# MLP hidden-operand splits: part of the low-half subtractions in the weight and operand stream moved from the Vector engine to GpSimd

A Trainium2 kernel in Tile, reviewed for correctness before it was run.

## The reference

~~~python
import jax, jax.numpy as jnp
from jax import lax
import numpy as np
D_MODEL = 1024
BATCH = 1
SEQ = 1024
DEPTH = 2
CHUNK = 64
LEFT_CHUNKS = 8
BAND_CHUNKS = LEFT_CHUNKS + 1
N_HEADS = 16
HEAD_DIM = D_MODEL // N_HEADS
REL_CLIP = 128
LRU_WIDTH = ((4 * D_MODEL // 3 + 127) // 128) * 128
N_LRU_BLOCKS = 16
LRU_BLOCK = LRU_WIDTH // N_LRU_BLOCKS
LRU_C = 8.0
CONV_WIDTH = 4
D_FF = 4 * D_MODEL
N_A_LAYERS = DEPTH // 2
N_B_LAYERS = DEPTH - N_A_LAYERS
EPS = 1e-6
kernel_name = "yoco_rglru_chunk_relbias_trunk"
def rms_norm(x, g):
    xf = x.astype(jnp.float32)
    y = xf * lax.rsqrt(jnp.mean(xf * xf, axis=-1, keepdims=True) + EPS)
    return (y * g.astype(jnp.float32)).astype(x.dtype)
def modulate(x, shift, scale):
    return x * (1 + scale[:, None, :]) + shift[:, None, :]
def causal_depthwise_conv(x, w, b):
    y = lax.conv_general_dilated(
        x, w[:, None, :].astype(x.dtype), window_strides=(1,),
        padding=[(CONV_WIDTH - 1, 0)],
        dimension_numbers=("NWC", "WIO", "NWC"),
        feature_group_count=x.shape[-1])
    return y + b
def rg_lru(x, w_a, b_a, w_x, b_x, lam):
    bsz, s, w = x.shape
    xb = x.reshape(bsz, s, N_LRU_BLOCKS, LRU_BLOCK)
    r = jax.nn.sigmoid(jnp.einsum("bsnd,nde->bsne", xb, w_a).reshape(bsz, s, w) + b_a)
    i = jax.nn.sigmoid(jnp.einsum("bsnd,nde->bsne", xb, w_x).reshape(bsz, s, w) + b_x)
    log_a = (-LRU_C * r.astype(jnp.float32)) * jax.nn.softplus(-lam.astype(jnp.float32))
    a = jnp.exp(log_a)
    mult = jnp.sqrt(-jnp.expm1(2.0 * log_a))
    u = mult * (i * x).astype(jnp.float32)
    def combine(left, right):
        a_l, b_l = left
        a_r, b_r = right
        return a_r * a_l, a_r * b_l + b_r
    _, h = lax.associative_scan(combine, (a, u), axis=1)
    return h.astype(x.dtype)
def recurrent_mixer(hn, w_in, conv_w, conv_b, gate_a_w, gate_a_b, gate_x_w, gate_x_b, lam, w_out):
    z = hn @ w_in
    gate, xr = jnp.split(z, 2, axis=-1)
    xr = causal_depthwise_conv(xr, conv_w, conv_b)
    y = rg_lru(xr, gate_a_w, gate_a_b, gate_x_w, gate_x_b, lam)
    return (y * jax.nn.gelu(gate)) @ w_out
def shared_kv(h, c_act, kv_norm_g, kv_ada_w, kv_ada_b, kv_w, k_norm_g):
    bsz, s, _ = h.shape
    shift, scale = jnp.split(c_act @ kv_ada_w + kv_ada_b, 2, axis=-1)
    hn = modulate(rms_norm(h, kv_norm_g), shift, scale)
    k, v = jnp.split(hn @ kv_w, 2, axis=-1)
    k = rms_norm(k.reshape(bsz, s, N_HEADS, HEAD_DIM), k_norm_g)
    v = v.reshape(bsz, s, N_HEADS, HEAD_DIM)
    pad = ((0, 0), (LEFT_CHUNKS * CHUNK, 0), (0, 0), (0, 0))
    return jnp.pad(k, pad), jnp.pad(v, pad)
def chunk_attention(hn, w_q, q_norm_g, rel_bias, w_o, k_pad, v_pad):
    bsz, s, d = hn.shape
    n_chunks = s // CHUNK
    band = BAND_CHUNKS * CHUNK
    left = LEFT_CHUNKS * CHUNK
    q = rms_norm((hn @ w_q).reshape(bsz, s, N_HEADS, HEAD_DIM), q_norm_g)
    q_chunks = q.reshape(bsz, n_chunks, CHUNK, N_HEADS, HEAD_DIM).transpose(1, 0, 2, 3, 4)
    rel = jnp.arange(CHUNK)[:, None] - (jnp.arange(band)[None, :] - left)
    rel_idx = jnp.clip(rel, -REL_CLIP, REL_CLIP) + REL_CLIP
    bias = rel_bias[:, rel_idx].astype(jnp.float32)
    scale = HEAD_DIM ** -0.5
    def one_chunk(args):
        qc, ci = args
        start = ci * CHUNK
        kc = lax.dynamic_slice_in_dim(k_pad, start, band, axis=1)
        vc = lax.dynamic_slice_in_dim(v_pad, start, band, axis=1)
        sc = jnp.einsum("bqhd,bkhd->bhqk", qc, kc,
                        preferred_element_type=jnp.float32) * scale + bias
        valid = (start - left + jnp.arange(band)) >= 0
        sc = jnp.where(valid[None, None, None, :], sc, -1e30)
        p = jax.nn.softmax(sc, axis=-1).astype(vc.dtype)
        return jnp.einsum("bhqk,bkhd->bqhd", p, vc)
    out = lax.map(one_chunk, (q_chunks, jnp.arange(n_chunks)))
    out = out.transpose(1, 0, 2, 3, 4).reshape(bsz, s, d)
    return out @ w_o
def sqrelu_mlp(hn, w1, w2):
    return jnp.square(jax.nn.relu(hn @ w1)) @ w2
def setup_inputs(seed: int = 0) -> dict:
    key = jax.random.key(seed)
    ks = jax.random.split(key, 32)
    f32 = jnp.float32
    D, W = D_MODEL, LRU_WIDTH
    def nrm(k, shape, fan_in):
        return jax.random.normal(k, shape, f32) * (fan_in ** -0.5)
    u = jax.random.uniform(ks[10], (N_A_LAYERS, W), f32, 0.9, 0.999)
    a0 = u ** (1.0 / LRU_C)
    lru_lambda = jnp.log(a0) - jnp.log1p(-a0)
    return {
        "x": jax.random.normal(ks[0], (BATCH, SEQ, D), f32),
        "c": jax.random.normal(ks[1], (BATCH, D), f32),
        "ada_w": nrm(ks[2], (DEPTH, D, 6 * D), D),
        "ada_b": 0.02 * jax.random.normal(ks[3], (DEPTH, 6 * D), f32),
        "norm1_g": 1.0 + 0.05 * jax.random.normal(ks[4], (DEPTH, D), f32),
        "norm2_g": 1.0 + 0.05 * jax.random.normal(ks[5], (DEPTH, D), f32),
        "mlp_w1": nrm(ks[6], (DEPTH, D, D_FF), D),
        "mlp_w2": nrm(ks[7], (DEPTH, D_FF, D), D_FF),
        "lru_w_in": nrm(ks[8], (N_A_LAYERS, D, 2 * W), D),
        "lru_conv_w": nrm(ks[9], (N_A_LAYERS, CONV_WIDTH, W), CONV_WIDTH),
        "lru_conv_b": 0.02 * jax.random.normal(ks[11], (N_A_LAYERS, W), f32),
        "lru_gate_a_w": nrm(ks[12], (N_A_LAYERS, N_LRU_BLOCKS, LRU_BLOCK, LRU_BLOCK), LRU_BLOCK),
        "lru_gate_a_b": 0.02 * jax.random.normal(ks[13], (N_A_LAYERS, W), f32),
        "lru_gate_x_w": nrm(ks[14], (N_A_LAYERS, N_LRU_BLOCKS, LRU_BLOCK, LRU_BLOCK), LRU_BLOCK),
        "lru_gate_x_b": 0.02 * jax.random.normal(ks[15], (N_A_LAYERS, W), f32),
        "lru_lambda": lru_lambda,
        "lru_w_out": nrm(ks[16], (N_A_LAYERS, W, D), W),
        "kv_norm_g": 1.0 + 0.05 * jax.random.normal(ks[17], (D,), f32),
        "kv_ada_w": nrm(ks[18], (D, 2 * D), D),
        "kv_ada_b": 0.02 * jax.random.normal(ks[19], (2 * D,), f32),
        "kv_w": nrm(ks[20], (D, 2 * D), D),
        "k_norm_g": 1.0 + 0.05 * jax.random.normal(ks[21], (HEAD_DIM,), f32),
        "attn_w_q": nrm(ks[22], (N_B_LAYERS, D, D), D),
        "q_norm_g": 1.0 + 0.05 * jax.random.normal(ks[23], (N_B_LAYERS, HEAD_DIM), f32),
        "rel_bias": 0.5 * jax.random.normal(ks[24], (N_B_LAYERS, N_HEADS, 2 * REL_CLIP + 1), f32),
        "attn_w_o": nrm(ks[25], (N_B_LAYERS, D, D), D),
    }
def reference(x, c, ada_w, ada_b, norm1_g, norm2_g, mlp_w1, mlp_w2,
              lru_w_in, lru_conv_w, lru_conv_b, lru_gate_a_w, lru_gate_a_b,
              lru_gate_x_w, lru_gate_x_b, lru_lambda, lru_w_out,
              kv_norm_g, kv_ada_w, kv_ada_b, kv_w, k_norm_g,
              attn_w_q, q_norm_g, rel_bias, attn_w_o):
    c_act = jax.nn.silu(c)
    h = x
    k_pad = None
    v_pad = None
    for layer in range(DEPTH):
        mod = c_act @ ada_w[layer] + ada_b[layer]
        sh1, sc1, g1, sh2, sc2, g2 = jnp.split(mod, 6, axis=-1)
        hn = modulate(rms_norm(h, norm1_g[layer]), sh1, sc1)
        if layer < N_A_LAYERS:
            y = recurrent_mixer(hn, lru_w_in[layer], lru_conv_w[layer], lru_conv_b[layer],
                                lru_gate_a_w[layer], lru_gate_a_b[layer],
                                lru_gate_x_w[layer], lru_gate_x_b[layer],
                                lru_lambda[layer], lru_w_out[layer])
        else:
            j = layer - N_A_LAYERS
            y = chunk_attention(hn, attn_w_q[j], q_norm_g[j], rel_bias[j], attn_w_o[j],
                                k_pad, v_pad)
        h = h + g1[:, None, :] * y
        hn = modulate(rms_norm(h, norm2_g[layer]), sh2, sc2)
        h = h + g2[:, None, :] * sqrelu_mlp(hn, mlp_w1[layer], mlp_w2[layer])
        if layer == N_A_LAYERS - 1:
            k_pad, v_pad = shared_kv(h, c_act, kv_norm_g, kv_ada_w, kv_ada_b, kv_w, k_norm_g)
    return h
_drawn_inputs = setup_inputs
def setup_inputs(seed=0):
    import zlib
    import numpy as np
    out = dict(_drawn_inputs(seed))
    spreads = {}
    factors = {'lru_gate_a_b': 8.0,
     'lru_gate_x_b': 8.0,
     'kv_norm_g': 7.375,
     'kv_ada_b': 8.0,
     'k_norm_g': 8.0,
     'attn_w_q': 2.73,
     'q_norm_g': 8.0,
     'rel_bias': 5.07}
    for name, (base, spread) in spreads.items():
        noise = np.random.default_rng([zlib.crc32(name.encode()), seed]).standard_normal(out[name].shape)
        drawn = base * np.exp(spread * noise) if base else spread * noise
        out[name] = __import__('jax').numpy.asarray(drawn.astype(out[name].dtype))
    for name, factor in factors.items():
        out[name] = (out[name] * factor).astype(out[name].dtype)
    return out
~~~

## The kernel before

This version passed the check below.

Parts that the change does not touch are left out, as marked.

~~~python
from contextlib import ExitStack
import concourse.bass as bass
import concourse.tile as tile
from concourse import mybir
from concourse.masks import make_identity
from concourse._compat import with_exitstack
F32 = mybir.dt.float32
F32R = mybir.dt.float32r
AF = mybir.ActivationFunctionType
ALU = mybir.AluOpType
AX = mybir.AxisListType.X
S = 1024
D = 1024
KD = 8
W = 1408
NT = 11
BLK = 88
NH = 16
HD = 64
EPS = 1e-6
HALF = 512
BIG = 1e30
# ... lines 23 to 29 left out
_VEC = {}
# ... lines 31 to 37 left out
NVEC = _off
STEPS = range(16)
PROD = [(0, 0, "B11", 0, True), (0, 1, "T1", 1, True), (1, 0, "T2", 0, False),
        (1, 1, "B22", 1, False), (2, 1, "B21", 2, True), (2, 0, "T3", 0, False),
        (3, 0, "T4", 0, False)]
HID = ["B11", "T2", "T1", "B22", "B21", "T3", "T4", "B12"]
HLOADS = [("B11", "T1"), ("T2", "B22"), ("B21", "T3"), ("T4",)]
NAMES = [x[2] for x in PROD]
class Stream:
    def __init__(self, nc, slot, wh, ws):
        self.nc, self.slot, self.wh, self.ws, self.ns = nc, slot, wh, ws, 7
        self.items = []
        self.loaded = self.raw = self.ring = self.pos = self.now = 0
        self.queue = {"p": [], "w": [], "a": [], "u": []}
        self.live = {"w": 0, "a": 0, "u": 0}
        self.cap = {"w": 8, "a": 0, "u": 3}
        self.lag = {"p": 4, "w": 0, "a": 2, "u": 4}
        self.hold = None
        self.used = -1
        self.stop = ()
        self.timed = self.early = self.strict = False
        self.stored = set()
        self.los, self.jobs = [], []
    def item(self, loads, parts, to="w", rows=128, raw=True, after=None, use=None,
             dep=None):
        it = dict(loads=loads, parts=parts, to=to, rows=rows, raw=raw, after=after, use=use, dep=dep,
                  n=len(self.items), at=0, op=[], left=1 if use else len(parts), need=[],
                  cost=sum(1 if one else 2 for _, _, one in parts))
        self.items.append(it)
        self.queue[to].append(it)
        return it
    def add(self, src, n, use=None):
        if use is None:
            return self.item([(0, n, src)], [(0, n, False)], rows=src.shape[0])
        prev = self.items[-1] if self.items else None
        return self.item([(0, n, src)], [], to="u", after=prev, use=lambda t: use(t[:, :n]))
    def add_quad(self, a11, a12, a21, a22, n, eng):
        both = (0, 2 * n, False)
        its = [self.item([(0, n, a11)], [both]), self.item([], [both]),
               self.item([(n, n, a12)], [both]),
               self.item([(0, n, a21), (n, n, a22)], [(n, n, True)])]
        def sums():
            x0, x1, x2, x3 = (it["st"] for it in its)
            a, b = slice(0, n), slice(n, 2 * n)
            for out, in0, in1, op in ((x0[:, b], x3[:, a], x3[:, b], ALU.add),
                                      (x2[:, a], x3[:, a], x0[:, a], ALU.subtract),
                                      (x1[:, a], x2[:, a], x3[:, b], ALU.add),
                                      (x1[:, b], x2[:, b], x1[:, a], ALU.subtract)):
                eng.tensor_tensor(out=out, in0=in0, in1=in1, op=op)
        pre = dict(its[3], parts=[], use=lambda t: sums(), left=1, raw=None, need=[its[3]], at=0,
                   mine=eng is self.nc.vector)
        self.queue["p"].append(pre)
        for it in its:
            it["need"] = [pre]
        return its
    def interleave(self, n):
        q = self.queue["w"]
        a, b = q[-n : -n // 2], q[-n // 2 :]
        q[-n:] = [x for two in zip(a, b) for x in two]
    def load(self, most=None):
        while self.loaded < (len(self.items) if self.hold is None else self.hold):
            it = self.items[self.loaded]
            if most is not None and it["n"] >= most:
                return
            if it["dep"] is not None and it["dep"] not in self.stored:
                return
            if it["raw"]:
                if self.raw >= self.ns:
                    return
                self.raw += 1
            else:
                if self.live["u"] >= self.cap["u"]:
                    return
                self.live["u"] += 1
            it["ring"] = it["raw"] and self.ring < 7
            if it["ring"]:
                self.ring += 1
                st = self.ws.tile([128, 1024], F32, name=f"ws{it['n']}", tag="ws")
            else:
                st = self.slot()
            for o, n, src in it["loads"]:
                dst = st[: src.shape[0], o : o + n]
                if len(src.shape) == 3:
                    dst = dst.rearrange("p (a b) -> p a b", b=src.shape[2])
                self.nc.sync.dma_start(dst, src)
            it["st"], it["tick"] = st, self.now
            self.loaded += 1
    def ready(self, it, kind, most):
        if it["n"] >= self.loaded or (most is not None and it["n"] >= most):
            return False
        if any(x["left"] and x["raw"] is None for x in it["need"]):
            return False
        if self.timed:
            t = self.items[it["n"]]["tick"]
            if self.now < t + self.lag[kind]:
                return False
        elif it["after"] is not None and it["after"]["left"]:
            return False
        if it["use"]:
            return not self.timed or kind == "p" or self.used < self.now
        return self.live[it["to"]] + (1 if it["parts"][it["at"]][2] else 2) <= self.cap[it["to"]]
    def step(self, it):
        it["left"] -= 1
        if it["use"]:
            if it["raw"] is None and self.strict and it["mine"]:
                los, self.los = self.los, []
                for low in los:
                    low[2]()
            it["use"](it["need"][0]["st"] if it["raw"] is None else it["st"])
            self.used = self.now
            self.at(0 if self.early else 2, self.release, it)
        else:
            c0, n, one = it["parts"][it["at"]]
            rows, src = it["rows"], it["st"][: it["rows"], c0 : c0 + n]
            def tile(what):
                if it["to"] == "a":
                    return self.slot(F32R)
                return self.wh.tile([128, 1024], F32R, name=f"{what}{it['n']}", tag="wh")
            early, hi = self.early, tile("wh")
            hi, lo = (hi[:, 0:n], hi[:, n : 2 * n]) if one else (hi, tile("wl"))
            self.nc.scalar.activation(out=hi[:rows, :n], in_=src, func=AF.Copy)
            it["at"] += 1
            def low():
                self.nc.vector.tensor_tensor(
                    out=lo[:rows, :n], in0=src, in1=hi[:rows, :n].bitcast(F32), op=ALU.subtract)
                it["op"].append((hi, lo))
                it["hi"], it["lo"] = it["op"][0]
                if not early and len(it["op"]) == len(it["parts"]):
                    self.at(2, self.release, it)
            self.live[it["to"]] += 1 if one else 2
            if self.timed:
                self.los.append((self.now - 1, n / HALF, low))
            else:
                low()
            if early and not it["left"]:
                self.release(it)
    def release(self, it):
        if it["raw"]:
            self.raw -= 1
            self.ring -= it["ring"]
        elif it["raw"] is False:
            self.live["u"] -= 1
    def at(self, d, f, *a):
        if self.timed and d:
            self.jobs.append((self.now + d, f, a))
        else:
            f(*a)
    def run(self):
        while True:
            due = [x for x in self.jobs if x[0] <= self.now]
            if not due:
                return
            for x in due:
                self.jobs.remove(x)
                x[1](*x[2])
    def late(self, cost, low):
        if self.timed:
            self.los.append((self.now, cost, low))
        else:
            low()
    def flush(self, most=4):
        keep = []
        for low in self.los:
            if most <= 0 or low[0] == self.now:
                keep.append(low)
                continue
            most -= low[1]
            low[2]()
        self.los = keep
    def tick(self, most=4):
        self.run()
        self.flush(most)
        self.now += 1
        self.pump()
    def drain(self):
        while self.jobs or self.los:
            jobs, self.jobs = self.jobs, []
            for _, f, a in jobs:
                f(*a)
            los, self.los = self.los, []
            for low in los:
                low[2]()
    def pump(self, most=None):
        more = True
        while more:
            more = False
            self.load(most)
            for kind, q in self.queue.items():
                if q and kind not in self.stop and self.ready(q[0], kind, most):
                    more = True
                    self.step(q[0])
                    if not q[0]["left"]:
                        q.pop(0)
    def next(self):
        while self.items[self.pos]["to"] != "w":
            self.pos += 1
        it = self.items[self.pos]
        self.pos += 1
        assert self.timed or "hi" in it, "split not emitted"
        return it
    def free(self, to, n):
        self.live[to] -= n
        self.pump()
    def done(self, it):
        self.free(it["to"], it["cost"])
@with_exitstack
def trunk(ctx: ExitStack, tc: tile.TileContext, I, out, dbg=None, stop=None):
    nc = tc.nc
    V, A_, PE, G = nc.vector, nc.scalar, nc.tensor, nc.gpsimd
    cp = ctx.enter_context(tc.tile_pool(name="cp", bufs=1))
    ap_ = ctx.enter_context(tc.tile_pool(name="ap", bufs=38))
    whp = ctx.enter_context(tc.tile_pool(name="whp", bufs=8))
    wsp = ctx.enter_context(tc.tile_pool(name="wsp", bufs=7))
    pp = tc.tile_pool(name="pp", bufs=8, space=bass.MemoryType.PSUM)
    pools = {"b": pp.__enter__()}
    dp = ctx.enter_context(tc.tile_pool(name="dp", bufs=1, space=bass.MemoryType.DRAM))
    cnt = [0]
    def slot(dt=F32, tag="a", shape=(128, 1024)):
        cnt[0] += 1
        return ap_.tile(list(shape), dt, name=f"s{cnt[0]}", tag=tag)
    def bank(shape=(128, 512)):
        cnt[0] += 1
        return pools["b"].tile(list(shape), F32, name=f"b{cnt[0]}", tag="b")
    def hs(half):
        return slice(half * HALF, (half + 1) * HALF)
    def mm3(ps, ah, al, bh, bl, start, stop, more=False):
        PE.matmul(ps, ah, bh, start=start, stop=False, skip_group_check=more)
        PE.matmul(ps, ah, bl, start=False, stop=False, skip_group_check=more)
        return PE.matmul(ps, al, bh, start=False, stop=stop, skip_group_check=more).ins
    def split(src, hi, lo):
        A_.activation(out=hi, in_=src, func=AF.Copy)
        V.tensor_tensor(out=lo, in0=src, in1=hi.bitcast(F32), op=ALU.subtract)
    vec = cp.tile([128, NVEC], F32, name="vec")
    nc.scalar.dma_start(vec, I["vecs"])
    def vc(n, i=0, w=1):
        o = _VEC[n][0] + i
        return vec[:, o : o + w]
    ident = cp.tile([128, 128], F32, name="ident")
    make_identity(nc, ident)
    ones = cp.tile([128, 128], F32, name="ones")
    G.memset(ones, 1.0)
    cb = cp.tile([128, 1024], F32, name="cb")
    mods = [cp.tile([128, 48], F32, name=f"mod{l}") for l in range(2)]
    kvmod = cp.tile([128, 16], F32, name="kvmod")
    aa = cp.tile([128, 40], F32, name="aa")
    ws = Stream(nc, slot, whp, wsp)
    def ada_use(dst, bias, after=None):
        def use(t):
            V.tensor_tensor_reduce(out=t, in0=t, in1=cb, op0=ALU.mult, op1=ALU.add, scale=1.0,
                                   scalar=bias, accum_out=dst)
            if after is not None:
                after()
        return use
    def gain(i, mod, j, g, m, w):
        V.scalar_tensor_tensor(out=aa[:, i * 8 + m : i * 8 + m + w],
                               in0=mod[:, j * 8 + m : j * 8 + m + w], scalar=1.0, in1=g,
                               op0=ALU.add, op1=ALU.mult)
    def ada_items(src, dst, bias, j, row, gi=None, g=None):
        its = []
        for m in range(8):
            after = None
            if g is not None and m == 7:
                after = lambda: gain(gi, dst, j, vc(g, 0, 8), 0, 8)
            its.append((src[row + m], 1024,
                        ada_use(dst[:, j * 8 + m : j * 8 + m + 1], vc(bias, row + m), after)))
        return its
    ada = I["ada"]
    def part(l, j):
        gi, g = {1: (2 * l, f"n1g{l}"), 4: (2 * l + 1, f"n2g{l}")}.get(j, (None, None))
        return ada_items(ada[l], mods[l], f"ab{l}", j, j * 8, gi, g)
    rest = part(0, 2) + part(0, 4) + part(0, 3) + part(0, 5)
    def some(n):
        for _ in range(n):
            if rest:
                ws.add(*rest.pop(0))
    def gate_item(bs):
        for b in bs:
            if b % 4 == 0:
                ws.add(I["gates"][b // 4], 8 * BLK)
    def w_in(*us):
        for u in us:
            ws.add(I["w_in"][u], 1024)
    w_in(NT, NT + 1, 0, NT + 2, 1, NT + 3)
    gate_item(_done(0) + _done(1))
    w_in(2)
    gate_item(_done(2))
    w_in(3)
    for t in range(4, NT):
        w_in(NT + t)
        some({8: 3, 9: 2, 10: 3}.get(t, 0))
        gate_item(_done(t - 1))
        w_in(t)
    gate_item(_done(NT - 1))
    ygd = dp.tile([NT, 128, S], F32, name="ygd")
    ygits = []
    def yg_items(n):
        for _ in range(n):
            k = len(ygits)
            ygits.append(ws.item([(0, S, ygd[k])], [(0, HALF, True), (HALF, HALF, True)], to="a",
                                 dep=k))
    def w_out(c, j):
        kn = 4 if c else 3
        ws.add(I["w_out"][c * 4 + j][:, : kn * 256], kn * 256)
    for j in range(4):
        if j == 0:
            yg_items(3)
        w_out(0, j)
        if j == 0:
            yg_items(4)
        w_out(1, j)
        some(4)
    yg_items(4)
    for j in range(4):
        w_out(2, j)
    rest = rest[:8] + part(1, 1) + part(1, 0)
    rest += ada_items(I["kvada"], kvmod, "kvb", 1, 8, 4, "kvg")
    rest += ada_items(I["kvada"], kvmod, "kvb", 0, 0)
    rest += part(1, 2) + part(1, 4) + part(1, 3) + part(1, 5)
    hid = dp.tile([16, 128, 8, HALF], F32, name="hid")
    hitems = {}
    assert len(rest) == 72
    def ada_late(n):
        for _ in range(n):
            if rest:
                src, _n, use = rest.pop(0)
                ws.item([(0, 1024, src)], [], to="u", raw=False, use=use)
    def hid_item(l, what):
        (p, nm), n = what[0], len(what)
        v, p = p, p % 16
        if n == 1:
            src = hid[p][:, HID.index(nm) : HID.index(nm) + 1]
        elif what[1][0] == v:
            i, d = HID.index(nm), HID.index(what[1][1]) - HID.index(nm)
            src = hid[p][:, i : i + d + 1 : d]
        else:
            src = hid[p : p + 2, :, HID.index(nm)].rearrange("a p b -> p a b")
        it = ws.item([(0, n * HALF, src)], [(x * HALF, HALF, True) for x in range(n)], to="a")
        for x, w in enumerate(what):
            hitems[(l, *w)] = (it, x)
    def mlp_units(l):
        for f in range(4):
            ws.add(I["w1"][l][f], 1024)
        for q in range(2, 16):
            u, v = I["w1"][l][2 * q], I["w1"][l][2 * q + 1]
            ws.add_quad(u[:, :512], u[:, 512:], v[:, :512], v[:, 512:], 512, V)
            ada_late(0 if l or q in (2, 14, 15) else 2 if q == 3 else 4 if q < 9 else 3)
        ws.interleave(8)
        for s in STEPS[: 16 if l else 15]:
            def quad(s):
                c = slice(s * 128, s * 128 + 512)
                ws.add_quad(*(I["w2"][l][s % 4][x][:, c] for x in range(4)), 512,
                            G if s else V)
            if s == 0:
                for nm in NAMES:
                    hid_item(l, [(0, nm), (1, nm)])
                    hid_item(l, [(2, nm), (3, nm)])
                    if nm == "B11":
                        quad(0)
                    elif nm == "T3":
                        quad(1)
            elif s > 1:
                quad(s)
            if l or s < 14:
                if s < 15:
                    for nms in HLOADS:
                        hid_item(l, [(s + 4, nm) for nm in nms])
        if l == 0:
            for e in range(2):
                ws.add(I["w2t"][e], 1024)
            hid_item(l, [(18, "B11"), (18, "B12")])
            hid_item(l, [(18, "B22"), (18, "B21")])
            hid_item(l, [(16, "B12"), (17, "B12")])
            hid_item(l, [(15, "B12")])
    mlp_units(0)
    for g in range(2):
        for i in range(4):
            ws.add(I["wq"][g * 4 + i], 1024)
    for g in range(4):
        for i in range(4):
            ws.add(I["wkv"][g * 4 + i], 1024)
        some(8)
    some(99)
    ws.hold = len(ws.items)
    for m in range(8):
        ws.add(I["wo"][m], 1024)
    mlp_units(1)
    class Norm:
        def __init__(self, h, a, sh):
            self.h, self.a, self.sh = h, a, sh
            self.acc = None
            self.r = slot()
            self.hh, self.hl = [None] * KD, [None] * KD
        def sq(self, k, cols, lag=1):
            n = cols.stop - cols.start
            if self.acc is None:
                self.acc = slot()
            if k == 0:
                A_.activation(out=self.acc[:, cols], in_=self.h[k][:, cols], func=AF.Square)
            else:
                t = slot()
                A_.activation(out=t[:, :n], in_=self.h[k][:, cols], func=AF.Square)
                ws.at(lag, lambda: V.tensor_tensor(out=self.acc[:, cols], in0=self.acc[:, cols],
                                                   in1=t[:, :n], op=ALU.add))
        def mm(self, half, ps=None):
            ps = ps or bank()
            for j in range(4):
                o = half * HALF + j * 128
                PE.matmul(ps[:, j : j + 1], self.acc[:, o : o + 128], ones[:, 0:1], start=True,
                          stop=True)
            cnt[0] += 1
            q = cp.tile([128, 16], F32, name=f"q{cnt[0]}", tag="q", bufs=2)
            v, s, y, u = (q[:, 4 * i : 4 * i + 4] for i in range(4))
            V.tensor_scalar(out=v, in0=ps[:, 0:4], scalar1=1.0 / D, scalar2=EPS, op0=ALU.mult,
                            op1=ALU.add)
            rsqrt(v, s, y, u)
            dg = slot()
            d3 = dg[:, :HALF].rearrange("p (a b) -> p a b", a=4)
            self.last = V.tensor_tensor(out=d3, in0=ident.unsqueeze(1).broadcast_to([128, 4, 128]),
                            in1=y.unsqueeze(2).broadcast_to([128, 4, 128]), op=ALU.mult).ins
            self.dg = dg
        def bc(self, half, ps=None):
            ps = ps or bank()
            PE.matmul(ps, ones, self.dg[:, :HALF], start=True, stop=True)
            A_.activation(out=self.r[:, hs(half)], in_=ps, func=AF.Copy)
        def mod(self, half, ks):
            modulate(self, ks, half, self.h, self.r, self.a, self.sh)
    def modulate(N, ks, half, h, r, a, sh):
        ts = []
        for k in ks:
            if N.hh[k] is None:
                N.hh[k], N.hl[k] = slot(F32R), slot(F32R)
            ts.append(slot()[:, :HALF])
            V.scalar_tensor_tensor(out=ts[-1], in0=h[k][:, hs(half)], scalar=a[:, k : k + 1],
                                   in1=r[:, hs(half)], op0=ALU.mult, op1=ALU.mult)
        for k, t in zip(ks, ts):
            A_.activation(out=N.hh[k][:, hs(half)], in_=t, func=AF.Identity, bias=sh[:, k : k + 1])
        for k, t in zip(ks, ts):
            hi, lo = N.hh[k][:, hs(half)], N.hl[k][:, hs(half)]
            V.scalar_tensor_tensor(out=lo, in0=t, scalar=sh[:, k : k + 1], in1=hi.bitcast(F32),
                                   op0=ALU.add, op1=ALU.subtract)
    class NormS(Norm):
        def __init__(self, h, a, sh):
            super().__init__(h, a, sh)
            self.op = {}
            cnt[0] += 1
            self.dram = dp.tile([KD, 128, S], F32, name=f"hsp{cnt[0]}")
        def sq(self, k, cols, lag=1):
            nc.sync.dma_start(self.dram[k][:, cols], self.h[k][:, cols])
            super().sq(k, cols, lag)
        def mod(self, half, ks):
            ts = [self.h[k][:, hs(half)] for k in ks]
            for k, t in zip(ks, ts):
                V.scalar_tensor_tensor(out=t, in0=t, scalar=self.a[:, k : k + 1],
                                       in1=self.r[:, hs(half)], op0=ALU.mult, op1=ALU.mult)
            def parts():
                for k, t in zip(ks, ts):
                    A_.activation(out=t, in_=t, func=AF.Identity, bias=self.sh[:, k : k + 1])
                    self.part(t, f"B{1 + k // 4}{1 + half}", k % 4)
            ws.at(1, parts)
        def part(self, src, name, k):
            o = slot(F32R)
            hi, lo = o[:, :HALF], o[:, HALF:]
            A_.activation(out=hi, in_=src, func=AF.Copy)
            def low():
                V.tensor_tensor(out=lo, in0=src, in1=hi.bitcast(F32), op=ALU.subtract)
                self.op[name, k] = (hi, lo)
            ws.late(1, low)
        def sums(self, k):
# ... lines 506 to 508 left out
            for out, in0, in1 in ((y[:, b], x[:, b], y[:, b]), (x[:, b], x[:, b], x[:, a]),
                                  (x[:, a], x[:, a], y[:, b]), (y[:, a], y[:, a], x[:, a])):
                V.tensor_tensor(out=out, in0=in0, in1=in1, op=ALU.subtract)
            for src, nm in ((x[:, b], "T1"), (x[:, a], "T2"), (y[:, b], "T3"), (y[:, a], "T4")):
                ws.at(1, self.part, src, nm, k)
    def rsqrt(v, s, y, u):
        A_.activation(out=s, in_=v, func=AF.Sqrt)
# ... lines 516 to 527 left out
    class Quads:
        def __init__(self):
            self.late = None
        def product(self, x, its, bk, n, mov, read, after):
            w, e, nm, b, new = PROD[x]
            it = its[w]
            for k in range(n):
                c = slice((e * n + k) * 128, (e * n + k) * 128 + 128)
                mh, ml = mov[nm, k]
                mm3(bk[b], it["hi"][:, c], it["lo"][:, c], mh, ml, new and k == 0, k == n - 1,
                    True)
            read(x, bk[b])
# ... lines 540 to 545 left out
        def end(self):
            if self.late is not None:
                late, self.late = self.late, None
                self.product(6, *late)
# ... lines 550 to 556 left out
        def pair(self, *two):
            two = [(a[0], [bank(), bank(), None], *a[1:]) for a in two]
            for x in (0, 2, 4):
                for n, a in enumerate(two):
# ... lines 561 to 563 left out
                    self.product(x + 1, *a)
                    if x == 0 and n == 0:
                        self.end()
            self.product(6, *two[0])
# ... lines 568 to 588 left out
    def head(k, nrm, more=False):
        if more and k < 4:
            nrm.mod(0, (k + 4,))
        if k == 1:
# ... lines 593 to 600 left out
    def dump(name, tiles):
        if dbg and name in dbg:
            for k, t in enumerate(tiles):
                nc.sync.dma_start(dbg[name][k], t if t.dtype == F32 else t.bitcast(F32))
# ... lines 605 to 628 left out
    sp = cp.tile([128, 8 * 16], F32, name="sp")
# ... lines 630 to 728 left out
    for k in range(3, KD):
# ... lines 730 to 739 left out
        else:
            for u in range(4):
                products((u,), 0, k)
                products((u,), 1, k)
                if u == 0:
                    ws.live["w"] -= first[0]["cost"]
                    ws.pump(5)
    ws.timed = True
    ws.lag["w"] = 2
    at = ws.at
# ... lines 750 to 833 left out
    def ycopy(b, tau):
        for u, ps, bs in _pieces(b):
            if u not in ym:
                ym[u] = slot()
            G.dma_start(ym[u][ps], tau[bs])
# ... lines 839 to 905 left out
    def part_of(ps, it, e, half, ys, first, last):
        n = len(ys)
        for k, y in enumerate(ys):
            s = slice(k * 256 + e * 128, k * 256 + e * 128 + 128)
            gh, gl = y["op"][half]
            mm3(ps, it["hi"][:, s], it["lo"][:, s], gh, gl, first and k == 0, last and k == n - 1)
    def into_h(m, half, ps):
        V.scalar_tensor_tensor(out=h[m][:, hs(half)], in0=ps, scalar=g1[:, m : m + 1],
                               in1=h[m][:, hs(half)], op0=ALU.mult, op1=ALU.add)
    chunks = [(half, e) for half in range(2) for e in range(2)]
    for j in range(4):
# ... lines 917 to 920 left out
        for c, ys in enumerate((ygits[:3], ygits[3:7])):
            for ps, (half, e) in zip(pss, chunks):
                part_of(ps, its[c], e, half, ys, c == 0, c == 1)
                if c:
                    into_h(2 * j + e, half, ps)
                elif j == 0 and half == 0:
                    load_h(2)
                tick()
# ... lines 929 to 961 left out
    def mlp(l, h, nrm, nxt, last=None):
        with ExitStack() as given:
            if l:
                given.enter_context(tc.manual_schedule())
            ws.timed = ws.early = True
            h = mlp_body(l, h, nrm, nxt, last)
            ws.drain()
            ws.timed = ws.early = False
        if l == 0:
            order.close()
        return h
    def mlp_body(l, h, nrm, nxt, last):
        g2 = mods[l][:, 40:48]
        def store(p, ca, cb_):
            f = "p (a b) -> p a b"
            def squares():
                if l == 0 and p in (0, 1, 2, 15):
                    nc.scalar.dma_start(hid[p][:, 0:8:7], ca.rearrange(f, a=2))
                else:
# ... lines 981 to 989 left out
            def rest_():
                nc.scalar.dma_start(hid[p][:, 1:3], ca.rearrange(f, a=2))
                nc.scalar.dma_start(hid[p][:, 5:7], cb_.rearrange(f, a=2))
            for d, job in zip({12: (2, 3, 4), 13: (2, 3, 4), 14: (2, 4, 10), 15: (6, 8, 13)}.get(p, (2, 4, 8)),
                              (squares, sums, rest_)):
                ws.at(d, job)
# ... lines 996 to 1077 left out
        quads.pair(hidden(14), hidden(15))
        if nxt is not None:
            nxt.h = h
        def add(m, half, ps):
# ... lines 1082 to 1085 left out
        def final():
            while finals:
                m, half = finals.pop(0)
                if last is not None:
                    last(h, (m,), half)
                else:
                    nxt.sq(m, hs(half))
        def operand(p, nm):
            it, x = hitems[l, p, nm]
            return it["op"][x]
        class Operands:
# ... lines 1097 to 1100 left out
        for s in STEPS[: 16 if l else 15]:
            m1, m2 = 2 * (s % 4), 2 * (s % 4) + 1
            spots = ((m1, 0), (m2, 1), (m1, 1), (m1, 1), (m1, 0), (m2, 1), (m2, 0))
            def read(x, ps, s=s, spots=spots):
                final()
                add(*spots[x], ps)
                if s > 11 and x > 2:
                    finals.append(spots[x])
            def after(x, s=s):
                ws.run()
                if x == 3 and s < 3:
                    reload(2 + 2 * s, 3 + 2 * s)
                if x == 6 and s in (1, 9):
                    ws.ns, ws.strict = 8 if s == 1 else 7, False
                if s < 15:
                    ws.live["a"] -= 4 if l == 0 and s == 14 and NAMES[x][0] == "T" else 1
            quads.step([ws.next() for _ in range(4)], 4, Operands(s), read, after)
        quads.end()
# ... lines 1119 to 1161 left out
    hsp = dp.tile([KD, 128, S], F32, name="hsp")
# ... lines 1163 to 1167 left out
    ssq = cp.tile([128, 2, 8, 16], F32, name="ssq")
    def tokens_out(dst, sq, g, t, ps):
        for p in range(4):
            A_.activation(out=dst[4 * g + p][:, t * 128 : (t + 1) * 128],
                          in_=ps[:, p * 128 : (p + 1) * 128], func=AF.Copy)
        if sq is not None:
            x = slot()
            A_.activation(out=x[:, :HALF], in_=ps, func=AF.Square)
            V.tensor_reduce(out=ssq[:, sq, t, 8 * g : 8 * g + 8],
                            in_=x[:, :HALF].rearrange("p (n d) -> p n d", n=8), axis=AX, op=ALU.add)
    def tokens(dst, N, sq, g, more=None):
        its = [ws.next() for _ in range(4)]
        for half in range(2):
            pss = [bank() for _ in range(4)]
            for k in range(KD):
                it, c = its[k // 2], slice((k % 2) * HALF, (k % 2) * HALF + HALF)
                for t, ps in enumerate(pss):
                    q = slice((4 * half + t) * 128, (4 * half + t + 1) * 128)
                    mm3(ps, N.hh[k][:, q], N.hl[k][:, q], it["hi"][:, c], it["lo"][:, c], k == 0,
                        k == KD - 1)
                if half == 0 and more:
                    more(k)
                if half and k % 2:
                    ws.done(it)
            for t, ps in enumerate(pss):
# ... lines 1193 to 1201 left out
    rqk = cp.tile([128, 2, 8, 16], F32, name="rqk")
    gqk, gk = (cp.tile([128, HD], F32, name=n) for n in ("gqk", "gk"))
# ... lines 1204 to 1234 left out
    pp = tc.tile_pool(name="pa", bufs=4, space=bass.MemoryType.PSUM)
    ps2 = tc.tile_pool(name="ps2", bufs=2, space=bass.MemoryType.PSUM)
# ... lines 1237 to 1255 left out
    LAY = {1: (0, 0), 0: (0, 1), 2: (1, 0), 3: (1, 1), 5: (2, 0), 4: (2, 1)}
    prep = {}
    def prepare(hd, part):
        p, e = hd // 2, hd % 2
        res = prep.setdefault(hd, {})
        if part < 2:
            nm, src = (("k", kt_), ("q", qt))[part]
            dup = wsp.tile([128, 1024], F32 if part == 0 else F32R, name=f"d{nm}{hd}", tag="ws")
            d4 = dup.rearrange("p (t r d) -> p t r d", t=8, r=2)
            s3 = src[p].rearrange("p (t c) -> p t c", t=8)[:, :, e * 64 : e * 64 + 64]
            if nm == "k":
                G.tensor_scalar(out=d4, in0=s3.unsqueeze(2).broadcast_to([128, 8, 2, 64]),
                                scalar1=1.0, scalar2=1.0, op0=ALU.mult, op1=ALU.mult)
# ... lines 1269 to 1274 left out
            hi = whp.tile([128, 1024], F32R, name=f"t{nm}{hd}", tag="wh")
            if nm == "k":
                lo = whp.tile([128, 1024], F32R, name=f"l{nm}{hd}", tag="wh")
            for half in range(2):
                ps = bank()
                for j in range(4):
                    t = half * 4 + j
                    PE.transpose(ps[:, j * 128 : (j + 1) * 128], dup[:, t * 128 : (t + 1) * 128],
                                 ident)
                if nm == "q":
                    A_.activation(out=hi[:, hs(half)], in_=ps, func=AF.Copy)
                else:
                    split(ps, hi[:, hs(half)], lo[:, hs(half)])
            res[nm] = hi
            if nm == "k":
                res["kl"] = lo
        if part < 2:
            return
        v2 = whp.tile([128, 1024], F32R, name=f"v{hd}", tag="wh")
# ... lines 1294 to 1308 left out
    def scores(hd, j):
        R = prep[hd]
        bn = bns[hd % 2]
        ptile = []
        sm = cp.tile([128, 8], F32, name=f"sm{hd}_{j}", tag="sm", bufs=4)
        for e in range(2):
# ... lines 1315 to 1318 left out
            sc = pools["s"].tile([128, 1024], F32, name=f"sc{cnt[0]}", tag="s")
# ... lines 1320 to 1345 left out
    def trans(hd, j, ptile, n):
        hi, lo = pts[n % 2]
        npos = range({0: 4, 1: 2}.get(j, 0), 6)
        for b in range(3):
            pos = [q for q in npos if LAY[q][0] == b]
            if not pos:
                continue
            ps = bank((128, 2, 256))
            for q in pos:
                kt = 2 * j - 4 + q
                for e in range(2):
                    i = 2 * j + e
                    if not (max(0, i - 4) <= kt <= i):
                        continue
                    col = 512 - (i - kt) * 128
# ... lines 1361 to 1367 left out
    def values(hd, j, n):
        R = prep[hd]
        hi, lo = pts[n % 2]
        npos = range({0: 4, 1: 2}.get(j, 0), 6)
        if j % 2 == 0:
            obank[hd, j // 2] = bank((128, 2, 256))
# ... lines 1374 to 1381 left out
        if j % 2:
            p, e = hd // 2, hd % 2
            if hd % 2 == 0 and j == 1:
                opair[p] = slot()
            tmp = slot()[0:64, :HALF]
            o2 = ob.rearrange("p a b -> p (a b)")
            A_.activation(out=tmp, in_=o2[64:128], func=AF.Copy)
            V.tensor_tensor(out=opair[p][e * 64 : e * 64 + 64, hs(j // 2)], in0=o2[0:64], in1=tmp,
                            op=ALU.add)
            if e == 1 and j == 3:
                oh[p], ol[p] = slot(F32R), slot(F32R)
                G.tensor_scalar(out=oh[p], in0=opair[p], scalar1=1.0, scalar2=1.0, op0=ALU.mult,
# ... lines 1394 to 1400 left out
    N = len(todo)
    LAG = 3
    for n in range(N + LAG + 1):
        if n < N:
            hd, j = todo[n]
            if j >= 1 and hd + 1 < NH:
                prepare(hd + 1, j - 1)
            if j == 2 and hd == NH - 1:
                ws.hold = None
                ws.pump()
# ... lines 1411 to 1420 left out
    pp = ctx.enter_context(tc.tile_pool(name="pz", bufs=8, space=bass.MemoryType.PSUM))
# ... lines 1422 to 1445 left out
def layouts(inputs):
    import numpy as np
    g = {k: np.asarray(v) for k, v in inputs.items()}
    C = np.ascontiguousarray
    L = {}
# ... lines 1451 to 1505 left out
OUT = (8, 128, 1024)
TCARGS = dict(schedule_with_timeline_sim=True)
def kernel(**inputs):
# ... lines 1509 to 1512 left out
    L = layouts(inputs)
    nc = _bacc.Bacc("TRN2", target_bir_lowering=False, num_devices=1, dynamic_dma_scratch_size=1024)
    arrays, I = {}, {}
    for n, a in L.items():
        arrays[f"in_{n}_dram"] = a
        I[n] = nc.dram_tensor(f"in_{n}_dram", a.shape, mybir.dt.from_np(a.dtype),
                              kind="ExternalInput").ap()
    out = nc.dram_tensor("out_0_dram", OUT, F32, kind="ExternalOutput").ap()
# ... lines 1521 to 1526 left out
~~~

## The change

The start of the second MLP matmul needs 28 hidden operands split into a high and a low F32R half, and the Vector engine computes every low half at a point where it is already busy. The change marks the items that hold hidden blocks 2 and 3, so that the second half of each is subtracted on GpSimd. Those GpSimd subtractions are issued at once and skip the paced Vector queue, which leaves the Vector budget per tick for the other work.

~~~diff
--- before.py
+++ after.py
@@ -156,17 +156,18 @@
             early, hi = self.early, tile("wh")
             hi, lo = (hi[:, 0:n], hi[:, n : 2 * n]) if one else (hi, tile("wl"))
             self.nc.scalar.activation(out=hi[:rows, :n], in_=src, func=AF.Copy)
             it["at"] += 1
+            pool = it.get("pool") == it["at"]
             def low():
-                self.nc.vector.tensor_tensor(
+                (self.nc.gpsimd if pool else self.nc.vector).tensor_tensor(
                     out=lo[:rows, :n], in0=src, in1=hi[:rows, :n].bitcast(F32), op=ALU.subtract)
                 it["op"].append((hi, lo))
                 it["hi"], it["lo"] = it["op"][0]
                 if not early and len(it["op"]) == len(it["parts"]):
                     self.at(2, self.release, it)
             self.live[it["to"]] += 1 if one else 2
-            if self.timed:
+            if self.timed and not pool:
                 self.los.append((self.now - 1, n / HALF, low))
             else:
                 low()
             if early and not it["left"]:
@@ -373,8 +374,9 @@
             src = hid[p : p + 2, :, HID.index(nm)].rearrange("a p b -> p a b")
         it = ws.item([(0, n * HALF, src)], [(x * HALF, HALF, True) for x in range(n)], to="a")
         for x, w in enumerate(what):
             hitems[(l, *w)] = (it, x)
+        return it
     def mlp_units(l):
         for f in range(4):
             ws.add(I["w1"][l][f], 1024)
         for q in range(2, 16):
@@ -389,9 +391,9 @@
                             G if s else V)
             if s == 0:
                 for nm in NAMES:
                     hid_item(l, [(0, nm), (1, nm)])
-                    hid_item(l, [(2, nm), (3, nm)])
+                    hid_item(l, [(2, nm), (3, nm)])["pool"] = 2
                     if nm == "B11":
                         quad(0)
                     elif nm == "T3":
                         quad(1)
~~~

## The check

The check is the build for the chip, then a run in the instruction-level simulator with its race detector on. The run must end, and the outputs must be finite and agree with the reference within bounds. The ways it can end:

A. it passes
B. a data race: two accesses to the same memory (SBUF, PSUM or DRAM) that nothing orders, a PSUM bank conflict among them
C. a semaphore race: a wait that different increments can meet, or an increment or clear that is not ordered with a wait and can change what the wait sees
D. deadlock or hang: instructions wait on each other for ever, whether the build finds the cycle, the simulator stops, or the run times out
E. NaN or inf turns up in an output or on the way
F. wrong values: finite, but they differ from the reference by more than the check allows
G. a read of memory that was never written or still holds another tile's data, or an access out of bounds
H. the build refuses the kernel: no space, an operand or instruction that the hardware rules do not allow, or a check of the builder such as low-precision accumulation
I. the chip stops the program with an error

## The review, before the run

**Which splits move.** `pool = it.get("pool") == it["at"]` is evaluated after `it["at"] += 1`. With `["pool"] = 2` it is true only for the second part of an item, which is hidden block 3. There are seven such items per layer, one for each entry of `NAMES`. Other items have no "pool" key, and `None == 1` is false, so they are unchanged.

**Engine legality.** The operands are `src` in SBUF staging and `hi`/`lo` in an SBUF slot, so no PSUM operand reaches GpSimd. An F32R output from GpSimd already exists in `G.tensor_scalar(out=oh[p], ...)`. The fp32 subtraction is the same arithmetic. Safe.

**Ordering of the data.** GpSimd reads `hi`, which ScalarE wrote just before in trace order, and `src`, which came by DMA. Tile tracks both and makes the semaphores. The two parts use separate slots and separate halves of the staging tile. No unordered access is visible.

**Early release.** `if early and not it["left"]: self.release(it)` only changes the host-side count. The staging slot still waits for every traced reader. The GpSimd read is now traced before the next load, which is no worse than the deferred Vector read.

**Deadlock.** A GpSimd subtraction waits for a ScalarE copy, which waits for a load and a free slot. Nothing visible makes the releaser of that slot wait for a later GpSimd instruction. Some scheduling lines are left out, so a small chance remains.

**Counts.** `live["a"]` still rises by one per part, and the amounts freed in `after` are unchanged.

**Order of `it["op"]`.** This place deserves the least trust. `low()` emits the subtraction and also performs `it["op"].append((hi, lo))`. The consumer indexes that list by position: `hitems[(l, *w)] = (it, x)`, then `return it["op"][x]`. So the append order must be the part order.

Before the change, both parts of a timed item went into `self.los`, and `flush` ran them in FIFO order. Now part 0 still goes to `self.los.append((self.now - 1, n / HALF, low))`, while part 1 takes the `else` branch and runs `low()` immediately.

Take a pump at `now = T`. The "a" item was loaded by tick T-2, so `ready` passes the lag test for both parts, which share one tick value. The first loop iteration steps part 0: its copy is emitted and (T-1, 1.0, low) is queued. `more` is true, so the loop repeats and steps part 1 in the same pump if one more "a" place is free. Part 1 appends at once. Part 0 appends only in `flush` of the next tick. The list becomes [block 3, block 2].

Two things could keep the order.
- The capacity could run out exactly between the parts. All 14 initial items have two parts, and the hidden operand of the last pair frees whole products (`for k in range(n)` with four k-blocks), so even amounts are likely. The code that sets `cap["a"]` is left out.
- A strict Vector quad-sum could flush `los` between the two parts. Quad 0 is the only visible w2 quad on Vector, so this cannot protect all seven names.

With the order swapped, `operand(2, nm)` returns block 3 and `operand(3, nm)` returns block 2. Both pairs exist and are finite, so no index error, NaN or unwritten read follows. Steps 2 and 3 then multiply the w2 rows of one block by the activations of the other, in both layers. Two of sixteen contraction groups are wrong, and the error reaches `h` through g2. That is far above the rounding that the hi/lo split protects. A race detector sees correct synchronisation on the wrong tile.

Chances: A 9%, B 2%, C 1%, D 4%, E 1%, F 79%, G 2%, H 2%, I 0%.

Forecast: F.

## The result

The version gave wrong values.

~~~text
output 0 (1, 1024, 1024): relative error 7.553e-01 (under 2e-2 is asked for); farthest at (0, 1019, 785): 58.327606201171875 for 3.887446880340576
~~~

## Why

**The fault.** The list `it["op"]` is filled in the order in which the low halves are emitted, and it is read by part number. The change makes the two orders differ for the marked items.

`step` handles one part at a time. It traces the ScalarE copy, raises `it["at"]`, and defines `low()`, which traces the subtraction and also runs `it["op"].append((hi, lo))`. The consumer finds its operand by position: `hitems[(l, *w)] = (it, x)`, then `return it["op"][x]`.

Before the change, both parts of a timed item went to `self.los`, and `flush` walked that list from the front, so block 2 was appended before block 3. After it, `pool = it.get("pool") == it["at"]` with the value 2 is true only for part 1, which is block 3. The condition `if self.timed and not pool:` sends part 0 to `self.los` and lets part 1 call `low()` at once.

**Order of events.** Take a `pump` at `now` = T.
1. Part 0 is stepped. Its copy is traced and (T-1, 1.0, low) is queued. The list holds nothing.
2. `more` is true, so the loop goes round and part 1 is stepped if one more "a" place is free. Its subtraction goes to GpSimd and block 3's pair is appended at index 0.
3. The next `flush`, or a later one if its budget is used up, runs part 0's `low()`. Block 2's pair lands at index 1.

`operand(2, nm)` now returns block 3, and `operand(3, nm)` returns block 2. All four halves (a high and a low one in each of two slots) are written and tracked, so the values are finite and every access is ordered. The products pair the weights of one block with the hidden activations of the other. The items are made in `mlp_units` for both layers, and the error enters the residual stream. The tool's relative error of 7.553e-01 against a limit of 2e-2 fits wrong operands, not rounding.

**What has nothing to do with it.** The arithmetic on GpSimd is the same fp32 subtraction into the same tile. `return it` in `hid_item` only gives access to the item. Unmarked items compare `None` with a number and behave as before.

**Repair.** No repair is shown. Two small ones follow from the code; both are not run.
- Use `["pool"] = 1`. Part 0 then appends at once and part 1's `low()` comes later from the queue, so the order holds whichever tick each part falls in. Block 2's subtraction moves to GpSimd instead of block 3's.
- Keep the value 2. Save the part number before `it["at"] += 1` and replace the append by `it["op"].insert(at, (hi, lo))`. With at most two parts per item the final list is in part order, and its length still serves the release test.

Both remove the swap and do not hide it from the check. Dropping `["pool"] = 2` makes the flag false everywhere, which is the behaviour of the version that passed.

**Not settled.** `cap["a"]` starts at 0 and the code that raises it is left out, so how many of the seven names per layer were swapped is not shown. If the capacity ran out between the two parts, and a flush reached part 0 first, that item stayed in order. The body of `Operands` is also left out. The one reported position does not separate the two layers.

## On a chip

The fault would do the same harm on a chip: the wrong tile is chosen while the program is built, so the instructions themselves name the wrong operands and nothing raises an error. This rests on the code, since `it["op"][x]` is resolved in Python before anything runs.

## The review in hindsight

The forecast and the cause were right. The deciding step was to notice that `low()` does two jobs, it "emits the subtraction and also performs `it["op"].append((hi, lo))`", and then to follow both parts through one pump.

Two supporting statements are flawed. The review says the last pair "frees whole products (`for k in range(n)` with four k-blocks), so even amounts are likely". The code that frees "a" places around that last pair is left out, so the printed code does not support this. The printed `after`, which belongs to the steps of the second matmul, subtracts 1 per product in the common case: `ws.live["a"] -= 4 if l == 0 and s == 14 and NAMES[x][0] == "T" else 1`. What remains of the argument against a capacity split between the parts is that all 14 initial items have two parts.

The review also says "Steps 2 and 3 then multiply the w2 rows of one block by the activations of the other". The slice `c = slice(s * 128, s * 128 + 512)` and the loads of `s + 4` point to a window of four blocks that moves by one per step. Blocks 2 and 3 would then be in use from step 0, and block 3 up to step 3. Neither flaw changes the outcome.

## What to carry to other kernels

When part of a paced queue is issued at once or moved to another engine, look for host-side bookkeeping inside the deferred function. A list that is appended to on emission and read by index depends on the emission order, so trace the order of the appends for two parts of one item. Correct synchronisation and finite values say nothing about whether the right tile was named; here, of the tool's checks, the comparison with the reference showed it.
